# A change to a kernel

A Trainium2 kernel in Tile for eight cores. Each change is traced through the code before it is run; then its result is given, and at the end why.

## The inputs

From the reference program:

~~~python
D_MODEL = 1024
BATCH = 1
SEQ = 1024
DEPTH = 1
D_ATTN = D_MODEL // 2
HEAD_DIM_A = 64
N_HEADS_A = D_ATTN // HEAD_DIM_A
DILATED_BRANCHES = ((128, 1), (512, 4), (2048, 16))
BAND_BLOCK = 128
D_MLSTM = D_MODEL // 2
N_HEADS_M = 4
HEAD_DIM_M = D_MLSTM // N_HEADS_M
CONV_WIDTH = 4
MLSTM_CHUNK = 128
D_MIX = D_ATTN + D_MLSTM
PROJ_WIDTHS = (D_ATTN, D_ATTN, D_ATTN, D_MLSTM, D_MLSTM, D_MLSTM, N_HEADS_M, N_HEADS_M)
N_EXPERTS = 32
TOP_K = 4
D_EXPERT = D_MODEL
SWIGLU_LIMIT = 7.0
SWIGLU_ALPHA = 1.702
MOE_BLOCK = 128
DEEPNORM_ALPHA = (2 * DEPTH) ** 0.25
DEEPNORM_BETA = (8 * DEPTH) ** -0.25
LN_EPS = 1e-5
RMS_EPS = 1e-6
kernel_name = "hymba_dilated_mlstm_moe_deepnorm"
~~~

The reference program's inputs, by name, type and shape, before any split over the cores:

~~~text
x: bfloat16 [1, 1024, 1024]
w_in: bfloat16 [1, 1024, 3080]
conv_w: bfloat16 [1, 4, 512]
conv_b: bfloat16 [1, 512]
w_mq: bfloat16 [1, 4, 128, 128]
w_mk: bfloat16 [1, 4, 128, 128]
b_igate: bfloat16 [1, 4]
b_fgate: bfloat16 [1, 4]
mnorm_g: bfloat16 [1, 512]
w_out: bfloat16 [1, 1024, 1024]
ln1_g: bfloat16 [1, 1024]
ln1_b: bfloat16 [1, 1024]
w_router: bfloat16 [1, 1024, 32]
b_router: bfloat16 [1, 32]
w_gate: bfloat16 [1, 32, 1024, 1024]
b_gate: bfloat16 [1, 32, 1024]
w_up: bfloat16 [1, 32, 1024, 1024]
b_up: bfloat16 [1, 32, 1024]
w_down: bfloat16 [1, 32, 1024, 1024]
b_down: bfloat16 [1, 32, 1024]
ln2_g: bfloat16 [1, 1024]
ln2_b: bfloat16 [1, 1024]
~~~

## The kernel

This version passes the check below. Parts that the changes do not touch are left out, as marked.

~~~python
import numpy as np
import concourse.bass as bass
from concourse import mybir
from concourse.replica_groups import PhysicalAddress, get_dma_mask_from_physical, logical_to_physical_core_id
BF = mybir.dt.bfloat16
F32 = mybir.dt.float32
U32 = mybir.dt.uint32
I32 = mybir.dt.int32
CAP = 256
SYNC = mybir.DependencyInfo(mybir.DependencyClass.Sync, mybir.DependencyReason.SCHED_ONLY)
ALU = mybir.AluOpType
ACT = mybir.ActivationFunctionType
AX = mybir.AxisListType
# ... lines 14 to 67 left out
def kernel(tc, ins, outs):
# ... lines 69 to 76 left out
    x = ins["x"]
    w_in = ins["w_in"]
# ... lines 79 to 83 left out
    with tc.sbuf_pool(name="wpool", bufs=4) as wpool, tc.sbuf_pool(name="keep", bufs=1) as keep, tc.sbuf_pool(name="b16", bufs=2) as b16p:
        psc = tc.psum_pool(name="ps", bufs=6)
        psp = psc.__enter__()
        poc = tc.psum_pool(name="po", bufs=2)
        pop = poc.__enter__()
# ... lines 89 to 94 left out
        idb = idt[:]
# ... lines 96 to 115 left out
        blk128 = cf[:, 516:524]
# ... lines 117 to 127 left out
        V = keep.tile([128, 8, 4, 5], BF, name="V")
# ... lines 129 to 131 left out
        mx_ = mix.__enter__()
        b2c = tc.sbuf_pool(name="b2", bufs=16)
        b2p = b2c.__enter__()
        f4c = tc.sbuf_pool(name="f4", bufs=2)
        f4p = f4c.__enter__()
        ptp = tc.sbuf_pool(name="ptp", bufs=3)
        ptpool = ptp.__enter__()
        s2c = tc.sbuf_pool(name="s2", bufs=4)
        s2p = s2c.__enter__()
# ... lines 141 to 148 left out
        def keep_busy(n, src):
            for i in range(n):
                nc.tensor.matmul(spin[:], src[:, 0:128], src[:, 0:512], start=True, stop=True, skip_group_check=True)
# ... lines 152 to 155 left out
        xs = b16p.tile([128, 8, 1024], BF, name="xs", tag="b16")
        xT = b16p.tile([128, 8, 1024], BF, name="xT", tag="b16")
# ... lines 158 to 171 left out
        for o, nm, k in ((0, "b_gate", 32), (32, "b_up", 32), (64, "b_down", 32), (96, "mnorm_g", 4), (100, "ln1_g", 8), (108, "ln1_b", 8),
                         (116, "conv_w", 4), (120, "conv_b", 1)):
            src = ins[nm][0]
# ... lines 175 to 178 left out
        nc.scalar.dma_start(out=big[:, 0:1], in_=ins["b_igate"][0].partition_broadcast(128), allow_slow_non_contiguous=True)
        nc.scalar.dma_start(out=big[:, 1:2], in_=ins["b_fgate"][0].partition_broadcast(128), allow_slow_non_contiguous=True)
# ... lines 181 to 185 left out
        nc.sync.dma_start(out=wmqk[:, 0, :], in_=ins["w_mq"][0, 0])
        nc.sync.dma_start(out=wmqk[:, 1, :], in_=ins["w_mk"][0, 0])
# ... lines 188 to 191 left out
        nc.sync.dma_start(out=wr[:], in_=ins["w_router"][0].rearrange("(k p) c -> p k c", p=128))
        nc.sync.dma_start(out=brt[:], in_=ins["b_router"][0].partition_broadcast(128))
        nc.sync.dma_start(out=xo[:], in_=x[0, bass.ds(pid * 128, 128), :])
        def xpose(t):
            p = ps(BF, [128, 8, 128])
            for d in range(8):
                nc.tensor.transpose(p[:, d, :], xs[:, t, 128 * d:128 * d + 128], idb)
# ... lines 199 to 211 left out
        nc.tensor.transpose(pcol[:], rows[:], idb)
# ... lines 213 to 231 left out
        def score(o, q, k, mask, first):
            nc.tensor.matmul(o, idb, mask, start=first, stop=False, skip_group_check=True)
            nc.tensor.matmul(o, q, k, start=False, stop=True, skip_group_check=True)
        def p1_local(g):
# ... lines 236 to 243 left out
            if g == 0:
                nc.vector.reduce_max(mxs[:, 0:1], p[:, 0, 128:256], axis=AX.X)
                nc.vector.reduce_max(mxs[:, 1:2], p[:, 1, :], axis=AX.X)
            else:
                nc.vector.reduce_max(mxs[:, 2 * g:2 * g + 2], p[:], axis=AX.X)
        def p1_four():
# ... lines 250 to 252 left out
            nc.vector.reduce_max(mxs[:, 8:12], p[:], axis=AX.X)
        def p1_four2(g):
# ... lines 255 to 258 left out
            nc.vector.reduce_max(mxs[:, 12 + 2 * g:14 + 2 * g], p[:], axis=AX.X)
        def p1_eight(g):
# ... lines 261 to 264 left out
            nc.vector.reduce_max(mxs[:, 16 + 4 * g:20 + 4 * g], p[:], axis=AX.X)
        keep_busy(3, xs[:, 3])
        qkproj(0)
        mm_ = tc.manual_schedule(engines={mybir.EngineType.PE, mybir.EngineType.DVE, mybir.EngineType.Activation})
        mm_.__enter__()
# ... lines 270 to 275 left out
        mm_.__exit__(None, None, None)
        for w in range(4):
            nc.vector.tensor_scalar(dg[:, w, :], idb, cols[:, 116 + w:117 + w], None, ALU.mult)
        wo = b16p.tile([128, 8, 1024], BF, name="wo", tag="b16")
        nc.sync.dma_start(out=wo[0:64], in_=ins["w_out"][0, 0:512, :].rearrange("(s p) c -> p s c", p=64))
        nc.sync.dma_start(out=wo[64:128], in_=ins["w_out"][0, 512:1024, :].rearrange("(s p) c -> p s c", p=64))
        for tl, nm in ((g1, "ln1_g"), (b1, "ln1_b"), (g2, "ln2_g"), (b2, "ln2_b")):
            nc.sync.dma_start(out=tl[:], in_=ins[nm][0].partition_broadcast(128))
        wts = {}
        def load_w(i, pool, halves=(0, 1)):
            e, nm = i // 3, ("w_gate", "w_up", "w_down")[i % 3]
            if (e, nm) not in wts:
                wts[e, nm] = pool.tile([128, 8, 1024], BF, name="wt", tag="b16" if pool is b16p else "wt")
            return [nc.sync.dma_start(out=wts[e, nm][:, 4 * hf:4 * hf + 4, :],
                                      in_=ins[nm][0, e, 512 * hf:512 * hf + 512, :].rearrange("(k p) c -> p k c", p=128)) for hf in halves]
        for i in range(4):
            load_w(i, wpool)
# ... lines 293 to 302 left out
        nc.vector.tensor_tensor(sel, idb[0:48, 0:16], idb[0:48, 16:32], ALU.add)
        nc.vector.tensor_tensor(sel, sel, idb[0:48, 32:48], ALU.add)
# ... lines 305 to 310 left out
        def gates_lf(pg):
# ... lines 312 to 316 left out
            nc.vector.scalar_tensor_tensor(lf, gf, 0.0, t1, ALU.min, ALU.subtract)
            nc.vector.memset(lfp[:, 0:1], 0.0)
            nc.vector.tensor_tensor_scan(lfp[:, 1:8], lf[:, 0:7], zer[:].to_broadcast([128, 7]), 0.0, ALU.add, ALU.add)
        def gates_sum():
            pG = ps(F32, [128, 8])
            nc.tensor.matmul(pG[:], tri_f, lf, start=True, stop=False, skip_group_check=True)
            nc.tensor.matmul(pG[:], ones_f, lfp, start=False, stop=True, skip_group_check=True)
            nc.vector.tensor_copy(G, pG[:])
            nc.vector.tensor_tensor(bj, gi, G, ALU.subtract)
            r1 = gs[:, 2:4, :].rearrange("p a b -> p (a b)")
            nc.vector.tensor_copy(T3[:, 0:16], GB[:])
            nc.vector.tensor_tensor(r1, GB[:], T3[:, 0:16], ALU.subtract)
            nc.vector.tensor_copy(T3[:, 16:32], r1)
            nc.vector.tensor_tensor(T3[:, 32:48], r1, T3[:, 16:32], ALU.subtract)
        def gates_rows():
            p = ps()
            nc.tensor.matmul(p[0:48, 0:128], T3, idb, start=True, stop=True)
# ... lines 334 to 341 left out
        def conv(h):
            hs = slice(512 * h, 512 * h + 512)
# ... lines 344 to 350 left out
            nc.vector.scalar_tensor_tensor(xcT[:, hs], pc[:], cols[:, 120:121], sg[:], ALU.add, ALU.mult)
# ... lines 352 to 359 left out
        def vtok_a():
            p1 = ps(BF, [128, 8, 128])
            for t in range(8):
                nc.tensor.transpose(p1[:, t, :], vT[:, 128 * t:128 * t + 128], idb)
            nc.scalar.copy(va[:, 0, :, 0:64], p1[:, :, 0:64])
            return p1
        def vtok_b():
            p2 = ps(BF, [128, 2, 8, 64])
            for r in range(4):
                for b in range(2):
                    nc.tensor.transpose(p2[:, 0, 2 * r + b, :], vT[0:64, bass.ds(r + 512 * b, 128, step=4)], idb[0:64, 0:64])
            for b in range(8):
                nc.tensor.transpose(p2[:, 1, b, :], vT[0:64, bass.ds(b, 128, step=8)], idb[0:64, 0:64])
# ... lines 373 to 380 left out
        def bc_pe(h):
            bcs[h] = ps(F32, [128, 4, 128]), ps(F32, [128, 4, 128])
            for k, pp in enumerate(bcs[h]):
                for c in range(4):
                    o = 8 * k + 4 * h + c
                    nc.tensor.matmul(pp[:, c, :], sel[:, o:o + 1].to_broadcast([48, 128]), T3T, start=c == 0, stop=c == 3, skip_group_check=True)
        def bc_dve(h):
            pbb, pGb = bcs[h]
            carry = Bb[:, 3, 127:128] if h else zer[:]
            nc.vector.tensor_tensor_scan(Bb[:, 4 * h:4 * h + 4, :].rearrange("p c t -> p (c t)"), pbb[:].rearrange("p c t -> p (c t)"),
                                         carry.to_broadcast([128, 512]), 0.0, ALU.max, ALU.max)
            nc.vector.scalar_tensor_tensor(negm[:, 4 * h:4 * h + 4, :], pGb[0:64], -1.0, Bb[0:64, 4 * h:4 * h + 4, :], ALU.mult, ALU.subtract)
        def bpost():
            nc.vector.tensor_copy(Bend[:], Bb[:, :, 127])
            nc.vector.tensor_tensor(wcol_[:], bj[:], Bend[:], ALU.subtract)
            nc.vector.tensor_tensor(dcol[:, 1:8], Bend[:, 0:7], Bend[:, 1:8], ALU.subtract)
        def bpost2(hh):
            for h in (hh,):
                Xh = s2p.tile([128, 4, 128], F32, name="X", tag="s2")
                Rh = s2p.tile([128, 4, 128], F32, name="R", tag="s2")
                for c in range(4):
                    nc.vector.scalar_tensor_tensor(Xh[:, c, :], mTf, bj[:, 4 * h + c:4 * h + c + 1], Bb[:, 4 * h + c, :], ALU.add, ALU.subtract)
                c0 = 1 if h == 0 else 0
                nc.gpsimd.tensor_tensor(Rh[:, c0:4, :], Bend[:, 4 * h + c0 - 1:4 * h + 3].unsqueeze(2).to_broadcast([128, 4 - c0, 128]), Bb[:, 4 * h + c0:4 * h + 4, :], ALU.subtract)
# ... lines 405 to 410 left out
        def rowmax():
            pmx = ps(F32, [128, 2, 8])
            for r in range(4):
                for b in range(2):
                    nc.tensor.matmul(pmx[:, 0, 4 * b:4 * b + 4], perm2[:, r, :], rh2[:, 4 * b + r, :], start=r == 0 and b == 0, stop=r == 3, skip_group_check=True)
            for b in range(8):
                nc.tensor.matmul(pmx[:, 1, :], perm3[:, b, :], rh3[:, b, :], start=False, stop=b == 7, skip_group_check=True)
            nc.vector.tensor_tensor(mt[:], mxs[:, 0:8], pmx[:, 0, :], ALU.max)
            nc.vector.tensor_tensor(mtb[:], mt[:], pmx[:, 1, :], ALU.max)
        def maxrow(h):
            p = ps()
            for b in range(4):
                nc.tensor.matmul(p[0:1, 128 * b:128 * b + 128], mtb[:, 4 * h + b:4 * h + b + 1], idb, start=b == 0, stop=b == 3, skip_group_check=True)
# ... lines 424 to 428 left out
        def pv(h, o, vt, pt):
            nc.tensor.matmul(o, vt, pt, start=opened[h], stop=False, skip_group_check=True)
# ... lines 431 to 457 left out
        def S(g):
            cur, tot = groups[g]
            p = ps()
            for (kk, qq, mm, vt, outsl, n), off in cur:
                score(p[:, off:off + n], kk, qq, mm, off == 0)
# ... lines 463 to 465 left out
        def PV(g):
            cur, pt = groups[g]
            for (kk, qq, mm, vt, outsl, n), off in cur:
# ... lines 469 to 477 left out
        def qkm(h):
            hs = slice(512 * h, 512 * h + 512)
            p = ps()
            nc.tensor.matmul(p[:], wmqk[:, 0, :], xcT[:, hs], start=True, stop=True)
            nc.scalar.mul(qm[:, hs], p[:], 128.0 ** -0.5)
            p = ps()
            nc.tensor.matmul(p[:], wmqk[:, 1, :], xcT[:, hs], start=True, stop=True)
            nc.vector.tensor_copy(km[:, hs], p[:])
            p = ps(F32, [128, 4, 128])
            for c in range(4):
                nc.tensor.matmul(p[:, c, :], xcT[:, 512 * h + 128 * c:512 * h + 128 * c + 128], wmqk[:, 1, :], start=c == 0, stop=True, skip_group_check=True)
# ... lines 489 to 510 left out
        def weights():
            nc.scalar.activation(wcol_[:], wcol_[:], ACT.Exp)
            nc.scalar.activation(dcol[:, 1:8], dcol[:, 1:8], ACT.Exp)
            nc.gpsimd.tensor_tensor(vw[:], vm[:], wcol_[:].unsqueeze(2).to_broadcast([128, 8, 128]), ALU.mult)
# ... lines 515 to 522 left out
        def state(h):
            p = ps(F32, [128, 4, 128])
            for c in range(4 * h, min(7, 4 * h + 4)):
                nc.tensor.matmul(p[:, c % 4, :], kt[:, c, :], vw[:, c, :], start=c % 4 == 0, stop=True, skip_group_check=True)
# ... lines 527 to 536 left out
        def intra(h):
            p = ps(F32, [128, 4, 128])
            for c in range(4 * h, 4 * h + 4):
                nc.tensor.matmul(p[:, c % 4, :], km[:, 128 * c:128 * c + 128], qm[:, 128 * c:128 * c + 128], start=c % 4 == 0, stop=True, skip_group_check=True)
# ... lines 541 to 545 left out
        def router_pool():
            nc.gpsimd.tensor_tensor(gwr, wr[:], g1c.unsqueeze(2).to_broadcast([128, 8, 32]), ALU.mult)
            nc.gpsimd.tensor_tensor(gb_wr[:, :, 32:64], wr[:], b1c.unsqueeze(2).to_broadcast([128, 8, 32]), ALU.mult)
# ... lines 549 to 555 left out
        def hm_num(h):
            p = ps(F32, [128, 4, 128])
            for c in range(4 * h, 4 * h + 4):
                nc.tensor.matmul(p[:, c % 4, :], vm[:, c, :], PT[:, c, :], start=c % 4 == 0, stop=c == 0, skip_group_check=True)
                if c:
                    nc.tensor.matmul(p[:, c % 4, :], Cb[:, c, :], qs[:, c, :], start=False, stop=True, skip_group_check=True)
# ... lines 562 to 570 left out
        def la_out(h):
            hs = slice(512 * h, 512 * h + 512)
# ... lines 573 to 575 left out
            nc.vector.tensor_tensor(snd[0:64, hs], po[h][0:64, :], la[:], ALU.mult)
        assert len(groups) == 9, len(groups)
        mm_ = tc.manual_schedule(engines={mybir.EngineType.PE, mybir.EngineType.DVE, mybir.EngineType.Activation, mybir.EngineType.Pool})
        mm_.__enter__()
# ... lines 580 to 584 left out
        nc.vector.tensor_tensor(rh2[:], mxs[:, 8:16].unsqueeze(2).to_broadcast([128, 8, 4]), own2.unsqueeze(1).to_broadcast([128, 8, 4]), ALU.mult)
        p1_eight(0)
        p1_eight(1)
        nc.vector.tensor_tensor(rh3[:], mxs[:, 16:24].unsqueeze(2).to_broadcast([128, 8, 8]), own3.unsqueeze(1).to_broadcast([128, 8, 8]), ALU.mult)
# ... lines 589 to 599 left out
        S(0)
        S(1)
# ... lines 602 to 619 left out
        S(2)
# ... lines 621 to 623 left out
        S(3)
# ... lines 625 to 629 left out
        S(4)
# ... lines 631 to 635 left out
        S(5)
        PV(3)
        PV(4)
        h0 = hm_num(0)
        S(6)
        PV(5)
        hm_div(0, *h0)
        S(7)
        h1 = hm_num(1)
        PV(6)
        S(8)
        router_pe()
        PV(7)
        la_out(0)
        hm_div(1, *h1)
        PV(8)
        la_out(1)
        mm_.__exit__(None, None, None)
        dump("snd", snd[:])
        warm = ps()
        def busy(n, src):
            for i in range(n):
                nc.tensor.matmul(warm[:], idb, src, start=True, stop=True, skip_group_check=True)
        mm_ = tc.manual_schedule(engines={mybir.EngineType.PE})
        mm_.__enter__()
        busy(7, zt[:, 0:512])
        busy(4, snd[:, 0:512])
        rcv = b2t([128, 8, 128], "rcv")
        with tc.collective(replica_groups=GROUPS, shared_outs=[rcv[:]], sems=1) as cc:
            inc = cc.remote_dma_broadcast_einops(rcv[:], snd[:].rearrange("p (s t) -> p s t", s=8), remote_sem=cc.sems[0],
                                                 rearrange="R p S t -> S p R t")
            cc.wait_inc(cc.sems[0], inc, acquire=[rcv[:]])
        epsr = mx_.tile([128, 1], F32, name="epsr")
        nc.vector.memset(epsr[:], 1e-6)
        mm_.__exit__(None, None, None)
        mm_ = tc.manual_schedule(engines={mybir.EngineType.PE, mybir.EngineType.DVE, mybir.EngineType.Activation})
        mm_.__enter__()
        sq = b2t([128, 8, 128], "sq")
        rs = b2t([128, 4, 128], "rs")
        rsl = s2p.tile([128, 4, 128], F32, name="rsl", tag="s2")
        rc2 = b2t([128, 8, 128], "rc2")
        hm = b2t([128, 8, 128], "hm")
        nc.gpsimd.tensor_copy(rc2[0:64], rcv[0:64])
        psss = [ps(F32, [128, 2, 128]) for _ in range(2)]
        S4_ = [slice(0, 4), slice(4, 8)]
        sqis = [nc.vector.tensor_tensor(sq[64:128, S4_[g]], rcv[64:128, S4_[g]], rcv[64:128, S4_[g]], ALU.mult) for g in range(2)]
# ... lines 682 to 688 stand in the diff
                for i in range(2):
                    nc.tensor.matmul(psss[g][:, h, :], ones_o[64:128, :], sq[64:128, 4 * g + 2 * h + i, :], start=(h == 0 and i == 0), stop=i == 1, skip_group_check=True)
        busy(5, rcv[:, 0:4, :])
        for g in range(2):
            nc.vector.tensor_tensor(hm[64:128, S4_[g]], rcv[64:128, S4_[g]], gm[64:128, S4_[g]], ALU.mult)
        for g in range(2):
            nc.scalar.activation(rsl[64:128, 2 * g:2 * g + 2], psss[g][64:128], ACT.Ln, bias=epsr[64:128])
            nc.scalar.activation(rs[64:128, 2 * g:2 * g + 2], rsl[64:128, 2 * g:2 * g + 2], ACT.Exp, scale=-0.5)
            nc.vector.tensor_tensor(rc2[64:128, S4_[g]].rearrange("p (h i) t -> p h i t", i=2), hm[64:128, S4_[g]].rearrange("p (h i) t -> p h i t", i=2),
                                    rs[64:128, 2 * g:2 * g + 2].unsqueeze(2).to_broadcast([64, 2, 2, 128]), ALU.mult)
        st1 = mx_.tile([128, 2, 6], F32, name="st1")
        hT = f4t([128, 8, 128], "hT")
        z = f4t([128, 1024], "z")
        pys = [ps(), ps()]
        def wout(h, g):
            for s in range(4 * g, 4 * g + 4):
                nc.tensor.matmul(pys[h][:], rc2[:, s, :], wo[:, s, 512 * h:512 * h + 512], start=s == 0, stop=s == 7)
# ... lines 706 to 712 stand in the diff
                nc.tensor.transpose(pt_[:, d, :], z[:, 512 * h + 128 * d:512 * h + 128 * d + 128], idf)
            nc.scalar.copy(hT[:, 4 * h:4 * h + 4], pt_[:])
        pl = ps(F32, [128, 32])
        def router(h):
            for d in range(4 * h, 4 * h + 4):
                nc.tensor.matmul(pl[:], hT[:, d, :], gwr[:, d, :], start=d == 0, stop=d == 7)
        wout(0, 0)
        wout(1, 0)
        wout(0, 1)
        resid(0)
# ... lines 723 to 730 stand in the diff
        rstd1 = mx_.tile([128, 1], F32, name="rstd1")
        nc.scalar.activation(rstd1[:], mv1[:, 1:2], ACT.Ln, bias=epsl[:])
        nc.scalar.activation(rstd1[:], rstd1[:], ACT.Exp, scale=-0.5)
        nmu = mx_.tile([128, 1], F32, name="nmu")
        nc.vector.tensor_scalar(nmu[:], mv1[:, 0:1], -1.0, None, ALU.mult)
        zg1 = hres
        lg = mx_.tile([128, 32], F32, name="lg")
        v8 = mx_.tile([128, 8], F32, name="v8")
        H = [slice(512 * h, 512 * h + 512) for h in range(2)]
        nc.vector.scalar_tensor_tensor(zg1[:, H[0]], z[:, H[0]], mv1[:, 0:1], g1[:, H[0]], ALU.subtract, ALU.mult)
        nc.vector.scalar_tensor_tensor(hb[:, H[0]], zg1[:, H[0]], rstd1[:], b1[:, H[0]], ALU.mult, ALU.add)
        nc.vector.scalar_tensor_tensor(lg[:], cg[:], nmu[:], pl[:], ALU.mult, ALU.add)
        nc.vector.scalar_tensor_tensor(lg[:], lg[:], rstd1[:], cbr[:], ALU.mult, ALU.add)
        nc.vector.max(v8[:], lg[:])
        nm = mx_.tile([128, 1], F32, name="nm")
        nc.vector.tensor_scalar(nm[:], v8[:, 0:1], -1.0, None, ALU.mult)
        ex = mx_.tile([128, 32], F32, name="ex")
        last_exp = nc.scalar.activation(ex[:], lg[:], ACT.Exp, bias=nm[:])
        nc.scalar.preload_act_table_set("sigmoid_and_others")
        nc.vector.scalar_tensor_tensor(zg1[:, H[1]], z[:, H[1]], mv1[:, 0:1], g1[:, H[1]], ALU.subtract, ALU.mult)
        gsum = mx_.tile([128, 1], F32, name="gsum")
        nc.vector.scalar_tensor_tensor(gts[:], lg[:], v8[:, 3:4], ex[:], ALU.is_ge, ALU.mult, accum_out=gsum[:])
        nc.vector.reciprocal(gsum[:], gsum[:])
        last_g = nc.vector.tensor_scalar(gts[:], gts[:], gsum[:], None, ALU.mult)
        nc.vector.scalar_tensor_tensor(hb[:, H[1]], zg1[:, H[1]], rstd1[:], b1[:, H[1]], ALU.mult, ALU.add)
        nc.vector.scalar_tensor_tensor(hres[:], zg1[:], rstd1[:], b1[:], ALU.mult, ALU.add)
        mm_.__exit__(None, None, None)
        dump("gts", gts[:])
        dump("h", hres[:])
        nc.gpsimd.tensor_copy(V[:], vals)
        s2c.__exit__(None, None, None)
        ptp.__exit__(None, None, None)
        f4c.__exit__(None, None, None)
        b2c.__exit__(None, None, None)
        mix.__exit__(None, None, None)
        poc.__exit__(None, None, None)
        psc.__exit__(None, None, None)
        with tc.sbuf_pool(name="w2", bufs=1) as w2, tc.sbuf_pool(name="moe", bufs=1) as mo, tc.sbuf_pool(name="moe2", bufs=2) as mo2, \
                tc.sbuf_pool(name="sp", bufs=3) as sp, \
                tc.psum_pool(name="psg", bufs=2) as psg, tc.psum_pool(name="psd", bufs=4) as psd, tc.psum_pool(name="pst", bufs=2) as pst:
            NE = (mybir.EngineType.PE, mybir.EngineType.DVE, mybir.EngineType.Activation)
            bias3 = mo.tile([128, 96], F32, name="bias3")
            nc.scalar.copy(bias3[:], cols[:, 0:96])
            nc.scalar.activation(bias3[:, 32:64], cols[:, 32:64], ACT.Identity, bias=1.0)
            def wb(e):
                return lambda j, t: wts[e, ("w_gate", "w_up", "w_down")[j]][:, :, 128 * t:128 * t + 128], lambda j, t: bias3[:, 32 * j + 8 * e + t:32 * j + 8 * e + t + 1]
            gw = mo.tile([128, 8, CAP], BF, name="gw")
            uw = mo.tile([128, 8, CAP], BF, name="uw")
            sw = mo.tile([128, 8, CAP], BF, name="sw")
            yw = mo.tile([128, 8, CAP], BF, name="yw")
            for tl in (gw, uw):
                nc.scalar.mul(tl[:].rearrange("p a b -> p (a b)"), cb[:, 1024:3072], 0.0)
            for tl in (sw, yw):
                nc.gpsimd.memset(tl[:], 0.0)
            xg = [mo.tile([128, 1024], BF, name=f"xg{k}") for k in range(8)]
            G4 = mo.tile([128, 8, 4], F32, name="G4")
            M4 = mo.tile([128, 8, 4], BF, name="M4")
            pos = mo.tile([128, 8, 4], F32, name="pos")
            gat = mo.tile([128, 8], F32, name="gat")
# ... lines 790 to 795 stand in the diff
                                     skip_group_check=True)
            def index(sx, ixo, gto, ac, n=2):
                nc.vector.tensor_tensor(ac, sx[:, 0:n, 4], slot_neg[:, 0:n], ALU.mult)
                nc.vector.tensor_tensor(ac, ac, sx[:, 0:n, 0], ALU.add)
                nc.vector.tensor_tensor(sx[:, 0:n, 4], sx[:, 0:n, 1], slot_hi[:, 0:n], ALU.add)
                nc.vector.tensor_tensor(ixo, ac, sx[:, 0:n, 4], ALU.add)
                nc.vector.tensor_tensor(gto, sx[:, 0:n, 2], sx[:, 0:n, 3], ALU.add)
            with tc.collective(replica_groups=GROUPS, shared_outs=[gall[:], hall[0:1024, :]], sems=3) as cc:
                i0 = cc.remote_dma_broadcast_einops(hall[0:1024, 0:256], hb[:, 0:256], remote_sem=cc.sems[2], repeat="R p c -> S (R p) c")
                i1 = cc.remote_dma_broadcast_einops(gall[:], gts[:], remote_sem=cc.sems[0], repeat="R p c -> S p R c")
                i2 = cc.remote_dma_broadcast_einops(hall[0:1024, 256:1024], hb[:, 256:1024], remote_sem=cc.sems[1], repeat="R p c -> S (R p) c")
                cc.wait_inc(cc.sems[0], i1, acquire=[gall[:]])
                cc.wait_inc(cc.sems[2], i0, acquire=[hall[0:1024, 0:256]])
# ... lines 809 to 815 stand in the diff
            for r in range(7):
                nc.tensor.matmul(pp[:, r + 1:8, :], ones_b, M4[:, r:r + 1, :].to_broadcast([128, 7 - r, 4]), start=False, stop=r == 6, skip_group_check=True)
            pcn = pst.tile([1, 4], F32, name="pcn", tag="pst")
# ... lines 819 to 828 stand in the diff
            def find(e, S, sx):
                pidx = psd.tile([128, 2, 5], F32, name="pidx", tag="psd")
                for h in range(2):
                    slots(S, pidx[:, h, :], e, h, 0)
                return lambda: nc.vector.tensor_copy(sx[:], pidx[:])
            def locate(e, sx):
                sl = slice(2 * e, 2 * e + 2)
                index(sx, ix[:, sl], gat[:, sl], acol[:, sl])
            def new_S():
                return sp.tile([128, 8, CAP], BF, name="S"), mo2.tile([128, 2, 5], F32, name="sx")
            def gather(k):
                return nc.gpsimd.indirect_dma_start(out=xg[k][:], out_offset=None, in_=hall[:, :],
                                                    in_offset=bass.IndirectOffsetOnAxis(ap=ix[:, k:k + 1], axis=0))
            def dyn(ap, rr, eng):
                return ap.shape_from_register(rr[eng]) if rr else ap
            def tr(xs_, both=True):
                xgT = mo2.tile([128, 8, CAP], BF, name="xgT")
                evict = []
                for h, xh in enumerate(xs_):
                    p = pst.tile([128, 8, 128], BF, name="pt", tag="pst")
                    for d in range(8):
                        nc.tensor.transpose(p[:, d, :], xh[:, 128 * d:128 * d + 128], idb)
                    evict.append((xgT[:, :, 128 * h:128 * h + 128], p))
                def finish():
                    for o, p in evict:
                        if both:
                            nc.vector.tensor_copy(o[:, 0:4], p[:, 0:4])
                            nc.scalar.copy(o[:, 4:8], p[:, 4:8])
                        else:
                            nc.vector.tensor_copy(o, p[:])
                return xgT, finish
            def gu(W3, bias, t, xgT, W, rr, pre=(), post=()):
                p = psg.tile([128, 2, CAP], F32, name="pg", tag="psg")
                for j in range(2):
                    for d in range(8):
                        nc.tensor.matmul(dyn(p[:, j, 0:W], rr, "PE"), W3(j, t)[:, d], dyn(xgT[:, d, 0:W], rr, "PE"),
                                         start=(j == 0 and d == 0), stop=d == 7, skip_group_check=True)
                g, u, s = gw[:, t, 0:W], uw[:, t, 0:W], sw[:, t, 0:W]
                for f in pre:
                    f()
                nc.vector.tensor_scalar(dyn(g, rr, "DVE"), dyn(p[:, 0, 0:W], rr, "DVE"), bias(0, t), 7.0, ALU.add, ALU.min)
                nc.scalar.activation(dyn(u, rr, "ACT"), dyn(p[:, 1, 0:W], rr, "ACT"), ACT.Identity, bias=bias(1, t))
                nc.scalar.activation(dyn(s, rr, "ACT"), dyn(g, rr, "ACT"), ACT.Sigmoid, scale=1.702)
                for f in post:
# ... lines 873 to 880 left out
                pre = {2: p01[:1], 4: p23[:1], 6: p45[:1], 7: p6[:1]}
                post = {2: p01[1:2], 3: p01[2:], 4: p23[1:2], 5: p23[2:], 6: p45[1:2], 7: (p45[2], p6[1])}
                for t in range(8):
                    gu(W3, bias, t, xgT, W, rr, pre.get(t, ()), post.get(t, ()))
                    mid(t)
                last()
                for f in (p7[0], p6[2], p7[1], p7[2]):
                    f()
            def dn(W3, bias, dts, W, rr):
                pd = {}
                def mm(dt, ts):
                    if dt not in pd:
                        pd[dt] = psd.tile([128, 512], F32, name="pd", tag="psd")
                    for t in ts:
                        nc.tensor.matmul(dyn(pd[dt][:, 0:W], rr, "PE"), W3(2, dt)[:, t], dyn(sw[:, t, 0:W], rr, "PE"),
                                         start=t == 0, stop=t == 7)
                def out_(dt):
                    nc.scalar.activation(dyn(yw[:, dt, 0:W], rr, "ACT"), dyn(pd[dt][:, 0:W], rr, "ACT"), ACT.Identity, bias=bias(2, dt))
                for dt in dts[:3]:
                    mm(dt, range(7))
                for dt in dts[:3]:
                    mm(dt, [7])
                    out_(dt)
                for dt in dts[3:]:
                    mm(dt, range(8))
                    out_(dt)
            def fin(e, c, blocks):
                prev = dve = mul = None
                for h, gcol, icol, ye in blocks:
                    p = pst.tile([128, 4, 128], BF, name="pf", tag="pst")
                    for d in range(4):
                        nc.tensor.transpose(p[:, d, :], yw[:, 4 * c + d, 128 * h:128 * h + 128], idb)
                    o = ye[:, 512 * c:512 * c + 512]
                    if h == 0:
                        dve = nc.vector.tensor_scalar(o, p[:].rearrange("p a b -> p (a b)"), gcol, None, ALU.mult)
                    else:
                        mul = nc.scalar.mul(o, p[:].rearrange("p a b -> p (a b)"), gcol)
                    sc = nc.gpsimd.indirect_dma_start(out=ypart[c][:, :], out_offset=bass.IndirectOffsetOnAxis(ap=icol, axis=0),
                                                      in_=o, in_offset=None, compute_op=ALU.add)
                    if prev is not None:
                        tc.declare_no_dep(sc.ins, prev.ins, reason="the two blocks of an expert hold different rows")
                    prev = sc
                return dve, mul
            def blocks(e):
# ... lines 925 to 937 stand in the diff
                    left = nc.values_load(rem[:].rearrange("o a b -> o (a b)")[:, bass.ds(k, 1)], min_val=-1024, max_val=1024,
# ... lines 939 to 946 stand in the diff
                            nc.vector.tensor_copy(bd_[:, j, :], bias3[:, bass.ds(e * 8 + 32 * j, 8)])
                        pd_ = mo2.tile([128, 8], F32, name="pd_")
                        nc.vector.tensor_scalar(pd_[:], pos[:, :, bass.ds(e, 1)].squeeze(2), blk128[:, bass.ds(k % 6 + 2, 1)], None, ALU.subtract)
                        Vd = mo2.tile([128, 8, 5], BF, name="Vd")
                        nc.vector.tensor_copy(Vd[:], V[:, :, bass.ds(e, 1), :].squeeze(2))
                        S = sp.tile([128, 8, CAP], BF, name="S")
                        for r in range(8):
                            nc.vector.tensor_scalar(S[:, r, 0:128], iota_c[:, 0:128], pd_[:, r:r + 1], None, ALU.is_equal)
                        pidx = psd.tile([128, 1, 5], F32, name="pidx", tag="psd")
                        for r in range(8):
                            nc.tensor.matmul(pidx[:, 0, :], S[:, r, 0:128], Vd[:, r, :], start=r == 0, stop=r == 7)
                        sx = mo2.tile([128, 2, 5], F32, name="sx")
                        nc.vector.tensor_copy(sx[:, 0:1], pidx[:])
                        index(sx, ixf[:], gatf[:], acf[:], 1)
                        nc.gpsimd.indirect_dma_start(out=xf[:], out_offset=None, in_=hall[:, :],
                                                     in_offset=bass.IndirectOffsetOnAxis(ap=ixf[:], axis=0))
                        xt, fx = tr([xf])
                        fx()
                        def wcols(nm, t):
                            return ins[nm][0, bass.ds(e, 1), :, bass.ds(128 * t, 128)].rearrange("o (k p) c -> p (o k) c", p=128)
                        n = 128
                        with tc.For_i(0, 8, 1) as t:
                            w = w2.tile([128, 2, 8, 128], BF, name="wf", tag="wt")
                            p = psg.tile([128, 2, CAP], F32, name="pg", tag="psg")
                            for j, nm in enumerate(("w_gate", "w_up")):
                                nc.sync.dma_start(out=w[:, j], in_=wcols(nm, t), allow_slow_non_contiguous=True)
                                for d in range(8):
                                    nc.tensor.matmul(p[:, j, 0:n], w[:, j, d, :], xt[:, d, 0:n], start=(j == 0 and d == 0), stop=d == 7, skip_group_check=True)
                            g, u, sg = gw[:, 0, 0:n], uw[:, 0, 0:n], gw[:, 1, 0:n]
                            nc.vector.tensor_scalar(g, p[:, 0, 0:n], bd_[:, 0, bass.ds(t, 1)], 7.0, ALU.add, ALU.min)
                            nc.scalar.activation(u, p[:, 1, 0:n], ACT.Identity, bias=bd_[:, 1, bass.ds(t, 1)])
                            nc.scalar.activation(sg, g, ACT.Sigmoid, scale=1.702)
                            nc.vector.tensor_scalar(u, u, -6.0, 8.0, ALU.max, ALU.min)
                            nc.vector.tensor_tensor(u, u, g, ALU.mult)
                            nc.vector.tensor_tensor(sw[:, bass.ds(t, 1), 0:n].squeeze(1), sg, u, ALU.mult)
                        with tc.For_i(0, 8, 1) as t:
                            w = w2.tile([128, 8, 128], BF, name="wf", tag="wt")
                            p = psd.tile([128, 512], F32, name="pd", tag="psd")
                            nc.sync.dma_start(out=w[:], in_=wcols("w_down", t), allow_slow_non_contiguous=True)
                            for d in range(8):
                                nc.tensor.matmul(p[:, 0:n], w[:, d, :], sw[:, d, 0:n], start=d == 0, stop=d == 7)
                            nc.scalar.activation(yw[:, bass.ds(t, 1), 0:n].squeeze(1), p[:, 0:n], ACT.Identity, bias=bd_[:, 2, bass.ds(t, 1)])
# ... lines 989 to 1008 stand in the diff
            def fetch(e, sx):
                locate(e, sx)
                for k in range(2 * e, 2 * e + 2):
                    gather(k)
            engs = {"PE": nc.tensor, "DVE": nc.vector, "ACT": nc.scalar}
            regs = []
            def extent(e):
                n = nc.values_load(cnt[:, e:e + 1], engines=NE, min_val=1, max_val=CAP,
                                   skip_runtime_bounds_check_because="the count is clamped to 1..CAP when it is written")
                rr = {}
                for nm, en in engs.items():
                    rr[nm] = en.shape_register(e)
                    en.move_shape([rr[nm]], [[(1, n)]])
                regs.append(rr)
            man = tc.manual_schedule(engines=set(NE))
            man.__enter__()
            S2, sx2 = early()
            extent(0)
            xt, fx = tr(xg[0:2])
            take2 = find(2, S2, sx2)
            fx()
            take2()
            fetch(2, sx2)
            S3, sx3 = new_S()
            onehot(3, S3, 0, 8)
            for e in range(4):
                nxt = []
                def mid(t):
                    if e and t in (1, 2):
                        fin(e - 1, t - 1, blocks(e - 1))
                    if e == 0 and t == 1:
                        find(3, S3, sx3)()
                        fetch(3, sx3)
                    if t == 4 and e < 3:
                        extent(e + 1)
                def last():
                    if e < 3:
                        nxt.extend(tr(xg[2 * e + 2:2 * e + 4], both=False))
                gate_up(*wb(e), xt, CAP, regs[e], mid, last)
                if nxt:
                    xt, fx = nxt
                if e < 3:
                    fx()
                    dn(*wb(e), range(8), CAP, regs[e])
                for i in ((7, 8, 9), (10, 11), (), ())[e]:
                    load_w(i, b16p if i == 11 else wpool)
            man.__exit__(None, None, None)
            rsum_ = b16p.tile([128, 2, 8, 512], BF, name="rsum", tag="b16")
            oall_ = w2.tile([128, 8, 1024], BF, name="oall", tag="wt")
            rsum = [rsum_[:, c] for c in range(2)]
            zh, zl = xg[0], xg[1]
            with tc.collective(replica_groups=GROUPS, shared_outs=[rsum[0][:], rsum[1][:]], shared_ins=[ypart[0][:, :], ypart[1][:, :]], sems=2) as cc:
                incs = []
                for c in range(2):
                    dn(*wb(3), range(4 * c, 4 * c + 4), CAP, regs[3])
                    last_dve, last_mul = fin(3, c, blocks(3))
                    if c:
                        with tc.issue_after(last_mul.ins):
                            nc.scalar.preload_act_table_set("natural_log_exp_and_others")
                    incs.append(cc.remote_dma_broadcast_einops(rsum[c][:], ypart[c][0:1024, :], remote_sem=cc.sems[c],
                                                               rearrange="R (S p) c -> S p R c"))
                for c in range(2):
                    cc.wait_inc(cc.sems[c], incs[c], acquire=[rsum[c][:]], acquire_for_writing=[ypart[c][:, :]])
            with tc.issue_after(last_dve.ins):
                nc.vector.tensor_scalar(zh[:], hres[:], ALPHA, None, ALU.mult)
                dzl = nc.vector.scalar_tensor_tensor(zl[:], hres[:], ALPHA, zh[:], ALU.mult, ALU.subtract)
            with tc.issue_after(dzl.ins):
                nc.vector.memset(oall_[:], 0.0)
            st = mo.tile([128, 3, 6], F32, name="st")
            spans = [(0, 0, 512), (1, 0, 256), (1, 256, 512)]
            pzs = []
            for c, a, b in spans:
                p = psd.tile([128, 512], F32, name="pz", tag="psd")
                for i, r in enumerate((zh, zl)):
                    nc.tensor.matmul(p[:, 0:b - a], idb, r[:, 512 * c + a:512 * c + b], start=i == 0, stop=False, skip_group_check=True)
                pzs.append(p[:, 0:b - a])
            for k, (c, a, b) in enumerate(spans):
                for r in range(8):
                    nc.tensor.matmul(pzs[k], idb, rsum[c][:, r, a:b], start=False, stop=r == 7, skip_group_check=True)
                if c == 0:
                    warm = psg.tile([128, 512], F32, name="warm", tag="psg")
                    for r in range(6):
                        nc.tensor.matmul(warm[:], idb, rsum[0][:, r, :], start=True, stop=True, skip_group_check=True)
                nc.vector.bn_stats(st[:, k, :], pzs[k])
            mv = mo.tile([128, 2], F32, name="mv")
            nc.vector.bn_aggr(mv[:], st[:].rearrange("p a b -> p (a b)"))
            nmu = mo.tile([128, 1], F32, name="nmu")
            nc.vector.tensor_scalar(nmu[:], mv[:, 0:1], -1.0, None, ALU.mult)
            rstd = mo.tile([128, 1], F32, name="rstd")
            nmr = mo.tile([128, 1], F32, name="nmr")
            ob = mo.tile([128, 1024], BF, name="ob")
            with tc.manual_schedule(engines={mybir.EngineType.DVE, mybir.EngineType.Activation}):
# ... lines 1101 to 1105 left out
                nc.vector.tensor_scalar(ob[:, 768:1024], pzs[2], mv[:, 0:1], rstd[:], ALU.subtract, ALU.mult)
# ... lines 1107 to 1111 left out
            with tc.collective(replica_groups=GROUPS, shared_outs=[oall_[:]], sems=4) as cc:
                for arm in tc.SwitchCoreId([mybir.EngineType.Pool], n=128):
# ... lines 1114 to 1129 left out
~~~

## The check

Each version is built for the chip and then run in the instruction-level simulator with its race detector on. The run must end, and the outputs must be finite and agree with the reference within bounds. A version can fail by a data race, a semaphore race, a deadlock, NaN or inf, wrong values, a read of memory that it has not written, or a refusal by the build. The simulator fills memory that was never written with NaN and refuses most reads of bytes that still belong to an earlier tile. Tile gives a tile its slot at its first write; tiles of one tag take their slots in the order in which the code first writes them, while other ready work may be reordered; a deadlock over slots is found when the kernel is built.

## Change 1, to the kernel above

~~~diff
--- before.py
+++ after.py
@@ -682,7 +682,7 @@
         hz = nc.sync.dma_start(out=hall[1024:1280, :].rearrange("(t p) c -> p t c", p=128), in_=zt[:].unsqueeze(1).to_broadcast([128, 2, 1024]))
         zeros = [nc.sync.dma_start(out=ypart[hh][0:1024, :].rearrange("(t p) c -> p t c", p=128), in_=zt[:, 0:512].unsqueeze(1).to_broadcast([128, 8, 512]))
                  for hh in range(2)]
-        for dma in [hz] + zeros + load_w(4, b16p, (0,)):
+        for dma in [hz] + zeros:
             tc.add_manual_dep(dma.ins, sqis[0].ins.name, SYNC, reason="the exchange of the features goes first")
         for g in range(2):
             for h in range(2):
@@ -706,7 +706,6 @@
         def resid(h):
             hs = slice(512 * h, 512 * h + 512)
             nc.vector.scalar_tensor_tensor(z[:, hs], xo[:, hs], ALPHA, pys[h][:], ALU.mult, ALU.add)
-            nc.vector.bn_stats(st1[:, h, :], z[:, hs])
         def ztr(h):
             pt_ = ps(F32, [128, 4, 128])
             for d in range(4):
@@ -723,8 +722,10 @@
         wout(1, 1)
         ztr(0)
         resid(1)
+        ztr(1)
+        for h in range(2):
+            nc.vector.bn_stats(st1[:, h, :], z[:, 512 * h:512 * h + 512])
         router(0)
-        ztr(1)
         router(1)
         mv1 = mx_.tile([128, 2], F32, name="mv1")
         nc.vector.bn_aggr(mv1[:], st1[:].rearrange("p a b -> p (a b)"))
@@ -790,6 +791,7 @@
             ix = mo.tile([128, 8], U32, name="ix")
             acol = mo.tile([128, 8], F32, name="acol")
             cnt = mo.tile([1, 8], I32, name="cnt")
+            rem = mo.tile([1, 4, 6], I32, name="rem")
             def slots(S, pidx, e, h, k0):
                 for r in range(8):
                     nc.tensor.matmul(pidx, S[:, r, 128 * h:128 * h + 128], V[:, r, e, :], start=(r == 0 and h == 0), stop=r == 7,
@@ -809,7 +811,7 @@
                 cc.wait_inc(cc.sems[1], i2, acquire=[hall[0:1024, 256:1024]])
             nc.vector.tensor_copy(G4[:], gall[:, :, bass.ds(pid * 4, 4)])
             m4 = nc.vector.tensor_scalar(M4[:], G4[:], 0.0, None, ALU.is_gt)
-            for dma in load_w(4, b16p, (1,)):
+            for dma in load_w(4, b16p, (0,)):
                 tc.add_manual_dep(dma.ins, m4.ins.name, SYNC, reason="the exchange of h goes first")
             pp = pst.tile([128, 8, 4], F32, name="pp", tag="pst")
             nc.tensor.matmul(pp[:], tri_s, M4[:], start=True, stop=False, skip_group_check=True)
@@ -819,10 +821,8 @@
             for r in range(8):
                 nc.tensor.matmul(pcn[:], ones_b[:, 0:1], M4[:, r, :], start=r == 0, stop=r == 7)
             nc.vector.scalar_tensor_tensor(pos[:], pp[:], 1.0, M4[:], ALU.add, ALU.mult)
-            nc.vector.tensor_copy(V[:, :, :, 2], G4[:])
-            nc.vector.tensor_tensor(V[:, :, :, 3], G4[:], V[:, :, :, 2], ALU.subtract)
-            nc.vector.tensor_scalar(cnt[:, 0:4], pcn[:], 1.0, float(CAP), ALU.max, ALU.min)
-            nc.vector.reduce_max(cnt[:, 4:5], pcn[:], axis=AX.X)
+            nc.gpsimd.tensor_copy(V[:, :, :, 2], G4[:])
+            nc.gpsimd.tensor_tensor(V[:, :, :, 3], G4[:], V[:, :, :, 2], ALU.subtract)
             def onehot(e, S, r0, r1):
                 for r in range(r0, r1):
                     nc.vector.tensor_scalar(S[:, r, :], iota_c, pos[:, r, e:e + 1], None, ALU.is_equal)
@@ -925,13 +925,29 @@
                 return [(h, gat[:, 2 * e + h:2 * e + h + 1], ix[:, 2 * e + h:2 * e + h + 1], xg[2 * e + h]) for h in range(2)]
             S0 = sp.tile([128, 8, CAP], BF, name="S")
             sx0 = mo.tile([128, 2, 5], F32, name="sx0")
+            man = tc.manual_schedule(engines=set(NE) | {mybir.EngineType.Pool})
+            man.__enter__()
             onehot(0, S0, 0, 8)
-            find(0, S0, sx0)()
+            take0 = find(0, S0, sx0)
+            nc.vector.tensor_scalar(cnt[:, 0:4], pcn[:], 1.0, float(CAP), ALU.max, ALU.min)
+            nc.vector.reduce_max(cnt[:, 4:5], pcn[:], axis=AX.X)
+            nc.vector.tensor_tensor(rem[:], pcn[:].unsqueeze(2).to_broadcast([1, 4, 6]), blk128[0:1, 2:8].unsqueeze(1).to_broadcast([1, 4, 6]), ALU.subtract)
+            take0()
+            locate(0, sx0)
+            for k in range(2):
+                gather(k)
+            S1, sx1 = new_S()
+            onehot(1, S1, 0, 8)
+            find(1, S1, sx1)()
+            locate(1, sx1)
+            for k in range(2, 4):
+                last_gather = gather(k)
+            for dma in load_w(4, b16p, (1,)):
+                tc.add_manual_dep(dma.ins, last_gather.ins.name, SYNC, reason="the gathers go first")
+            man.__exit__(None, None, None)
             ixf = mo.tile([128, 1], U32, name="ixf")
             gatf = mo.tile([128, 1], F32, name="gatf")
             acf = mo.tile([128, 1], F32, name="acf")
-            rem = mo.tile([1, 4, 6], I32, name="rem")
-            nc.vector.tensor_tensor(rem[:], pcn[:].unsqueeze(2).to_broadcast([1, 4, 6]), blk128[0:1, 2:8].unsqueeze(1).to_broadcast([1, 4, 6]), ALU.subtract)
             nmax = nc.values_load(cnt[:, 4:5], min_val=0, max_val=1024, skip_runtime_bounds_check_because="a count of the 1024 tokens")
             with tc.If(nmax > CAP):
                 with tc.For_i(0, 24, 1) as k:
@@ -939,8 +955,8 @@
                                           skip_runtime_bounds_check_because="a count of the 1024 tokens less a multiple of 128 up to 896")
                     with tc.If(left > 0):
                         e = k // 6
-                        xf = xg[0]
-                        for kk in range(1, 8):
+                        xf = xg[7]
+                        for kk in range(4, 7):
                             nc.gpsimd.memset(xg[kk][:, 0:1], 0.0)
                         bd_ = mo2.tile([128, 3, 8], F32, name="bd_")
                         for j in range(3):
@@ -989,20 +1005,11 @@
                         for c in range(2):
                             fin(0, c, [(0, gatf[:], ixf[:], xf)])
             def early():
-                locate(0, sx0)
-                for k in range(2):
-                    gather(k)
-                S, sx = new_S()
-                onehot(1, S, 0, 8)
-                find(1, S, sx)()
-                locate(1, sx)
-                for k in range(2, 4):
-                    last_gather = gather(k)
-                for dma in load_w(5, b16p) + load_w(6, w2):
-                    tc.add_manual_dep(dma.ins, last_gather.ins.name, SYNC, reason="the gathers go first")
+                load_w(5, b16p)
+                load_w(6, w2)
                 warm = pst.tile([128, 512], F32, name="warm", tag="pst")
                 for i in range(6):
-                    nc.tensor.matmul(warm[:], idb, S[:, 0:2, :], start=True, stop=True, skip_group_check=True)
+                    nc.tensor.matmul(warm[:], idb, S1[:, 0:2, :], start=True, stop=True, skip_group_check=True)
                 S2, sx2 = new_S()
                 onehot(2, S2, 0, 8)
                 return S2, sx2
~~~

### Trace

**Step 1. The hunks in order.**
- Hunk 1: `load_w(4, b16p, (0,))` leaves the list that waits on `sqis[0]` (tag "b16").
- Hunk 2: `bn_stats` leaves `resid`.
- Hunk 3: `ztr(1)` moves before `router(0)`, and both `bn_stats` come after it (`st1`, `z`, the "ps" slots).
- Hunk 4: `rem` is declared earlier in `mo`, [1,4,6] I32.
- Hunk 5: half 0 of weight 4 now waits on `m4`.
- Hunk 6: columns 2 and 3 of `V` are written by Pool. The `cnt` writes leave this place.
- Hunk 7: a manual schedule with Pool holds one-hot 0 and 1, both finds and locates, gathers 0 to 3, the `cnt` and `rem` writes, and half 1 of weight 4.
- Hunk 8: the overflow path uses `xg[7]`, and its memsets cover `xg[4..6]`.
- Hunk 9: `early()` shrinks to weights 5 and 6, a warm-up on `S1`, and S2.

**Step 2. Weight 4, both halves.** Does each half still have a writer, and does the tag order hold? i=4 gives e=1, `w_up`. The first call creates `wts[1, "w_up"]`. The second finds the key and writes `[:, 4:8, :]` from rows 512 to 1023. The "b16" first writes run xs, xT, wo, wt4, wt5, wt11, rsum over two slots. wt4 takes the slot of xT, whose printed uses end long before, and wt5 takes the slot of wo, last read by `wout(1, 1)`. The order is the old one. On the sync queue hz and both zero fills precede half 0, so nothing the gathers need from `hall` stands behind a wait on them. Half 1 waits on `last_gather`, and no gather reads weight 4. That leaves no cycle.

**Step 3. The statistics.** Is any `z` half read before it is written? The DVE program order is resid(0), resid(1), bn_stats of z[0:512], bn_stats of z[512:1024], then `bn_aggr`. Each bn_stats covers 512 fp32 in SBUF into st1[:, h, :], which has 6 columns. The two writes fill `st1` before `bn_aggr` reads it. The loop variable `h` at kernel level was already rebound by an earlier loop, and the helpers take `h` as a parameter.

**Step 4. PSUM slots around `ztr(1)`.** Could the swap of first writes between pl and the second pt_ make a cycle? If the helper uses one tag over six slots, the sequence from `warm` on is warm, psss0, psss1, pys0, pys1, pt_0, pt_1, pl. The seventh, pt_1, needs a free slot, for instance that of warm, last written by `busy(5, ...)`, which stands earlier on PE. The eighth, pl, needs another free slot, for instance that of psss0, read by the first Ln, which stands earlier on ACT than any hT copy. ztr(1) on PE needs resid(1), which needs wout(1,1), earlier on PE. ACT then copies hT half 0 and half 1, and router(0) and router(1) follow. Every wait points backwards in program order. pl has its own bank and opens it with start at d=0, so no other group clears its bits.

**Step 5. `V` on Pool.** Are the operands legal? G4 is F32 in SBUF, V is BF in SBUF, and shapes [128,8,4] match on both sides. No PSUM operand is involved, which matters because the Trainium skill's PSUM page says GpSimd cannot reach it. The subtract reads column 2, which the preceding Pool instruction wrote. The skill's GPSIMD page warns only about partitions that a different core wrote; here each core reads its own 16 partitions, and Tile tracks the dependency besides. The earlier `nc.gpsimd.tensor_copy(V[:], vals)` fills the other columns and is ordered before through the same tile. `slots` reads V on PE after both. The residual in column 3 is taken against the stored bf16 value, so whichever rounding Pool applies cancels.

**Step 6. `cnt` and `rem`.** Who writes them before their loads? DVE writes cnt[0:4], cnt[4:5] and rem inside the new block, before `nmax = nc.values_load(cnt[:, 4:5] ...)`. pcn lives in "pst" with two slots, pp and pcn. The next "pst" first write is the overflow transpose or `warm`, both after these reads. blk128[0:1, 2:8] gives six values against [1,4,6], the moved line unchanged. DVE with one PSUM input is legal.

**Step 7. The manual block, per engine.** Does any engine wait on something behind it?
- DVE: eight one-hots, three count ops, take0, five ops of locate(0), eight one-hots for S1, the copy of pidx1, locate(1).
- PE: sixteen slot matmuls on S0, then sixteen on S1.
- Pool: gathers 0, 1, 2, 3.

take0 waits on PE, which waits on S0 and V. Pool's V writes come before any gather in data order. In `slots`, start is set only at r=0 with h=0; h=1 writes other columns whose bits that start cleared, so it overwrites and then adds. pidx0 and pidx1 take two of four "psd" slots. The chain is acyclic.

**Step 8. Names.** `find`, `locate`, `new_S`, `gather` are defined above the block; `ix`, `gat`, `acol` and `slot_neg` are the old operands. `last_gather` is assigned at k=3 before the `load_w` loop uses it. `S1` is assigned before `early()` is called. `early` needs no removed local.

**Step 9. "S" and "sx" slots across the If.** Does the overflow tile overwrite S1, which `warm` still reads? The first writes are S0, S1, overflow S, S2, S3 over three slots. S0 and S1 hold two, and overflow S fits the third. S2 takes one that S0 or overflow S has released. S3 at worst needs S1, whose last reader is the six matmuls reading `S1[:, 0:2, :]`, issued before `onehot(3, ...)`. For "sx" with two slots: sx1, overflow sx, sx2, sx3. sx1 ends at locate(1), before the If. Its reads in `index` are complete in program order, so no reuse blocks.

**Step 10. The overflow path and the gathered rows.** Experts 0 and 1 now sit in xg[0..3] while the branch may run. Does it touch them? `xf = xg[7]` is gathered whole, transposed by `tr([xf])`, then overwritten by `fin` and scattered. The memsets hit kk=4, 5, 6 only. Trip 0 and a late trip k=23 (e=3) use the same buffers. xg[4..6] are rewritten fully by fetch(2) and gather(6), and xg[7] by gather(7) in fetch(3). Indices go through ixf, gatf and acf, not through columns 0 to 3 of ix and gat. So the early rows survive, and a memset range left at 1 to 7 would have damaged them. If the branch is skipped, xg[4..7] are first written by full-row gathers.

**Step 11. Early gathers against `hall`.** Is all of `hall` landed? The gather reads `hall[:, :]`. The collective acquires columns 0:256 with sems[2] and 256:1024 with sems[1], and hz covers rows 1024 to 1279. All three are earlier tracked writes.

**Step 12. Removed manual dependencies.** Weights 5 and 6 no longer wait on the last gather. That edge was for DMA priority by its reason text. The slot of wo and the "wt" slot in w2 are guarded by tile releases; overflow `wf` tiles precede wt6 in the same tag, as in the code order. SBUF growth is none, since `rem` only moved.

**Step 13. Weighing.** No fault was found. The riskiest new access is the set of rows gathered into xg[0..3] ahead of the overflow branch, closed by `xf = xg[7]` together with `for kk in range(4, 7)`. The second is S1 kept alive across the branch, closed by `bufs=3` of `sp`. Some doubt remains about how in-flight gathers meet the conditional block and its loops, on which the Trainium skill does not speak. The forecast is that the version passes.

Verdict before the run: it passes the check (chance of passing: 84 in 100).

### Result

The version passed the check.

## Why change 1 passed

A near version deadlocked:

~~~text
concourse.bass_interp.DeadlockException: Deadlock detected!
Tile wt_1877 (needed by I-1878, InstDMACopy from kernel.py::289) is waiting for a slot of tag 'wt' (without tag= or offset=, a tile's tag is its name) of pool 'wpool' (bufs=4); all of that tag's slots are held by wt_359, wt_362, wt_365, wt_368.
Tile wf_1395 (needed by I-1311, BassTileConditionalBlock from kernel.py::952) is waiting for a slot of tag 'wt' of pool 'w2' (bufs=1); all of that tag's slots are held by wt_1297.
Tile wt_2215 (needed by I-2216, InstDMACopy from kernel.py::289) is waiting for a slot of tag 'b16' of pool 'b16' (bufs=2); all of that tag's slots are held by wt_1187, wt_1294.
[cut]
~~~

From that version to this one:

~~~diff
--- before.py
+++ after.py
@@ -937,11 +937,11 @@
             for k in range(2):
                 gather(k)
-            S, sx = new_S()
-            onehot(1, S, 0, 8)
-            find(1, S, sx)()
-            locate(1, sx)
+            S1, sx1 = new_S()
+            onehot(1, S1, 0, 8)
+            find(1, S1, sx1)()
+            locate(1, sx1)
             for k in range(2, 4):
                 last_gather = gather(k)
-            for dma in load_w(4, b16p, (1,)) + load_w(5, b16p) + load_w(6, w2):
+            for dma in load_w(4, b16p, (1,)):
                 tc.add_manual_dep(dma.ins, last_gather.ins.name, SYNC, reason="the gathers go first")
             man.__exit__(None, None, None)
@@ -1006,7 +1006,9 @@
                             fin(0, c, [(0, gatf[:], ixf[:], xf)])
             def early():
+                load_w(5, b16p)
+                load_w(6, w2)
                 warm = pst.tile([128, 512], F32, name="warm", tag="pst")
                 for i in range(6):
-                    nc.tensor.matmul(warm[:], idb, S[:, 0:2, :], start=True, stop=True, skip_group_check=True)
+                    nc.tensor.matmul(warm[:], idb, S1[:, 0:2, :], start=True, stop=True, skip_group_check=True)
                 S2, sx2 = new_S()
                 onehot(2, S2, 0, 8)
~~~

The easiest place to break is the single slot of tag "wt" in `w2`, a pool with `bufs=1`. The overflow block writes `w2.tile([128, 2, 8, 128], BF, name="wf", tag="wt")` there. Weight 6, the `w_gate` of expert 2, goes to the same slot through `load_w(6, w2)`, and its readers are the matmuls of `gate_up` for e=2, after the block. Tiles of one tag are first written in code order. So `wf` must come first and be released before weight 6 takes the slot.

This version calls `load_w(6, w2)` in `early()`, which runs after the `tc.If`. The near version called it in the manual block, before the `tc.If`. Its message says so: `wf_1395`, needed by a BassTileConditionalBlock, waits for the slot of pool 'w2' held by `wt_1297`, which is weight 6, the only tile named `wt` that the printed code puts in `w2`. That tile is freed only by readers behind the block that waits. The waits of `wt_1877` on 'wpool' and `wt_2215` on 'b16' are likely consequences: the tiles they need freed are also read after the block.

The rename matters too. The overflow block rebinds `S` in the same function, so the near version's warm-up through `S` would have read the overflow tile (not run). `S1` keeps the one-hot tile of expert 1. The rule on slots comes from the stated check and the message.

The trace in hindsight. Step 12 decided it, in half a sentence: "overflow `wf` tiles precede wt6 in the same tag". That is the order the near version broke, but the trace did not say that `bufs=1` makes the reverse order a deadlock. Step 13 ranked the rows in `xg[0..3]` and the life of `S1` above it. Step 8 checked that `S1` is assigned before `early()`, yet not that the block rebinds `S`. Step 4 rested on an unseen helper for the "ps" slots and said "If". The pass shows that the simulator accepts the gathers placed before the conditional block. The text does not show whether the branch was taken, so step 13's doubt about its loops is not settled, and nothing is settled about the chip.

To carry over. When loads are moved across a conditional block, check for each pool tag whether a tile written before the block and read only after it holds a slot that the block's own tiles need, above all with `bufs=1`; check also that names used after the block are not rebound in it.
